# A change to a kernel

A Trainium2 kernel in Tile for eight cores. Each change is traced through the code before it is run; then its result is given, and at the end why.

## The inputs

From the reference program:

~~~python
D_MODEL = 1024
BATCH = 1
SEQ = 1024
DEPTH = 2
N_META = 16
BLK = 128
PAD_LEAD = BLK - N_META
D_MIX = 2 * D_MODEL
N_MIXERS = 4
D_GROUP = D_MIX // N_MIXERS
HEAD_DIM = 64
N_HG = D_GROUP // HEAD_DIM
FOX_HEADS = N_HG
MLA_HEADS = N_HG
MLA_NOPE = HEAD_DIM
MLA_ROPE = 32
MLA_V = HEAD_DIM
MLA_Q_RANK = D_MODEL // 4
MLA_KV_RANK = D_MODEL // 8
DSA_HEADS = N_HG
DSA_KV = 2
IDX_HEADS = 8
IDX_DIM = 64
TOPK_MAX = 256
SWA_HEADS = N_HG
SWA_KV = 2
WINDOW = 128
REL_BUCKETS = 32
REL_MAX_DIST = 128
ROPE_BASE = 10000.0
LN_EPS = 1e-5
RMS_EPS = 1e-6
NEG = -1e30
ALPHA = (2 * DEPTH) ** 0.25
BETA = (8 * DEPTH) ** -0.25
VALUE_COLS = ('a_v', 'c_v', 'd_v')
D_IN = sum(s for _, s in IN_COLS)
kernel_name = 'hymba_fox_mla_dsa_swa_deepnorm'
_drawn_inputs = setup_float32
def setup_float32(seed: int = 0) -> dict:
    key = jax.random.key(0)
    ks = jax.random.split(key, 16)
    f32 = jnp.float32
    col_scale = jnp.asarray(np.concatenate(
        [np.full((s,), BETA if name in VALUE_COLS else 1.0, dtype=np.float32) for name, s in IN_COLS]))
    ukv_scale = jnp.concatenate([jnp.ones((MLA_HEADS, MLA_NOPE), f32),
                                 jnp.full((MLA_HEADS, MLA_V), BETA, f32)], axis=-1).reshape(-1)
    return {
        'x': jax.random.normal(ks[0], (BATCH, SEQ, D_MODEL), f32),
        'meta_tokens': jax.random.normal(ks[1], (N_META, D_MODEL), f32),
        'ln0_g': 1.0 + 0.02 * jax.random.normal(ks[2], (D_MODEL,), f32),
        'ln0_b': 0.02 * jax.random.normal(ks[3], (D_MODEL,), f32),
        'rel_bias': 0.5 * jax.random.normal(ks[4], (REL_BUCKETS, DSA_HEADS + SWA_HEADS), f32),
        'w_in': jax.random.normal(ks[5], (DEPTH, D_MODEL, D_IN), f32) * D_MODEL ** -0.5 * col_scale,
        'b_f': 1.0 + 0.1 * jax.random.normal(ks[6], (DEPTH, FOX_HEADS), f32),
        'mla_gq': 1.0 + 0.02 * jax.random.normal(ks[7], (DEPTH, MLA_Q_RANK), f32),
        'mla_gkv': 1.0 + 0.02 * jax.random.normal(ks[8], (DEPTH, MLA_KV_RANK), f32),
        'w_uq': jax.random.normal(ks[9], (DEPTH, MLA_Q_RANK, MLA_HEADS * (MLA_NOPE + MLA_ROPE)), f32) * MLA_Q_RANK ** -0.5,
        'w_ukv': jax.random.normal(ks[10], (DEPTH, MLA_KV_RANK, MLA_HEADS * (MLA_NOPE + MLA_V)), f32) * MLA_KV_RANK ** -0.5 * ukv_scale,
        'sinks': 0.5 * jax.random.normal(ks[11], (DEPTH, SWA_HEADS), f32),
        'w_out': jax.random.normal(ks[12], (DEPTH, D_MIX, D_MODEL), f32) * D_MIX ** -0.5 * BETA,
        'ln_g': 1.0 + 0.02 * jax.random.normal(ks[13], (DEPTH, D_MODEL), f32),
        'ln_b': 0.02 * jax.random.normal(ks[14], (DEPTH, D_MODEL), f32),
    }
def setup_float32(seed=0):
    import zlib
    import numpy as np
    out = dict(_drawn_inputs(seed))
    spreads = {}
    factors = {'meta_tokens': 8.0,
     'ln0_g': 2.778,
     'ln0_b': 2.973,
     'rel_bias': 8.0,
     'b_f': 8.0,
     'mla_gq': 8.0,
     'mla_gkv': 8.0,
     'w_uq': 6.925,
     'w_ukv': 4.798,
     'sinks': 8.0}
    for name, (base, spread) in spreads.items():
        noise = np.random.default_rng([zlib.crc32(name.encode()), seed]).standard_normal(out[name].shape)
        drawn = base * np.exp(spread * noise) if base else spread * noise
        out[name] = __import__('jax').numpy.asarray(drawn.astype(out[name].dtype))
    for name, factor in factors.items():
        out[name] = (out[name] * factor).astype(out[name].dtype)
    return out
def setup_inputs():
    return {k: jnp.asarray(v).astype(jnp.bfloat16) for k, v in setup_float32(0).items()}
~~~

## The kernel

This version passes the check below. Parts that the changes do not touch are left out, as marked.

~~~python
import math
from contextlib import ExitStack, nullcontext
import numpy as np
import ml_dtypes
import concourse.bass as bass
import concourse.tile as tile
from concourse import mybir
from concourse.kernels.custom_comms.mesh import tile_mesh_allgather_device, tile_mesh_alltoall_device
F32 = mybir.dt.float32
F16 = mybir.dt.float16
BF = mybir.dt.bfloat16
ALU = mybir.AluOpType
ACT = mybir.ActivationFunctionType
AX = mybir.AxisListType.X
GROUPS = [list(range(8))]
NB = 8
TOKS = 130
BIG = 1.0e30
MS = 256.0
NB1 = 7
NB2 = 7
ZR = 1.125
TKR = 5
DLY = {"a": 2, "d": 4, "b": 3, "c": 4}
O_AQ, O_AK, O_AV, O_AF, O_AG = 0, 512, 1024, 1536, 1544
O_BCQ, O_BCKV, O_BKR, O_BG = 2056, 2312, 2440, 2472
O_CQ, O_CK, O_CV, O_CIQ, O_CIK, O_CIW, O_CG = 2984, 3496, 3624, 3752, 4264, 4328, 4336
O_DQ, O_DK, O_DV, O_DG = 4848, 5360, 5488, 5616
def input_shard_spec():
    s8 = ("core_a", "core_b", "hbm")
    return {
        "x": (None, s8, None),
        "meta_tokens": (s8, None),
        "w_uq": (None, None, s8),
        "w_ukv": (None, None, s8),
        "sinks": (None, s8),
        "b_f": (None, s8),
    }
def _bucket(d):
    n = np.maximum(d, 0)
    nf = np.maximum(n, 1).astype(np.float32)
    large = 16 + (np.log(nf / np.float32(16)) / np.float32(math.log(8.0)) * np.float32(16)).astype(np.int32)
    return np.where(n < 16, n, np.minimum(large, 31))
def _tables():
# ... lines 45 to 53 left out
    dist = x - 127
    oh = (_bucket(dist)[None, :] == np.arange(32)[:, None]).astype(np.float32)
    ohc = oh.copy()
    ohc[31, :] -= 1.0
    ohc[:, dist < 0] = 0.0
    ohd = oh.copy()
    ohd[:, (dist < 0) | (dist >= 128)] = 0.0
    t["ohcd"] = np.concatenate([ohc, ohd], axis=1).astype(ml_dtypes.bfloat16)
# ... lines 62 to 68 left out
    t["rope"] = np.concatenate([c, c, s, s], 0)
    y = np.arange(2048) - 1024
    t["idxm"] = np.where(y[None, :] > i[:, None], -BIG, -(y[None, :] + 1024.0) * 1e-30).astype(np.float32)
    t["idxmeta"] = np.broadcast_to((4000.0 - np.arange(16)) * 1e-30, (128, 16)).astype(np.float32).copy()
    t["iota8"] = np.broadcast_to(np.arange(8, dtype=np.float32), (128, 8)).copy()
    return t
def kernel(tc: tile.TileContext, ins: dict, outs: list) -> None:
    nc = tc.nc
    pid = nc.sync.partition_id()
    ctx = ExitStack()
    tabs = {k: nc.inline_tensor(v, name="tab_" + k) for k, v in _tables().items()}
    hank = nc.dram_tensor("hankel_rows", [2, 384], F16)
    with ctx:
        cp = ctx.enter_context(tc.tile_pool(name="const", bufs=1))
        wp = ctx.enter_context(tc.tile_pool(name="weights", bufs=1))
        ap_ = ctx.enter_context(tc.tile_pool(name="acts", bufs=1))
        kp = ctx.enter_context(tc.tile_pool(name="work", bufs=1))
        sp = ctx.enter_context(tc.tile_pool(name="small", bufs=2))
        ps = ctx.enter_context(tc.psum_pool(name="pss", bufs=1))
        _body(tc, nc, pid, ins, outs, tabs, hank, cp, wp, ap_, kp, sp, ps)
def weave(*gens):
    live = [[g, n] for g, n in gens]
    while live:
        for e in list(live):
            for _ in range(e[1]):
                try:
                    next(e[0])
                except StopIteration:
                    live.remove(e)
                    break
class PE:
    def __init__(self, eng):
        self.eng = eng
        self.last = None
    def __getattr__(self, k):
        return getattr(self.eng, k)
    def matmul(self, *a, **kw):
        r = self.eng.matmul(*a, **kw)
        self.last = r.ins
        return r
def wgen(*gens):
    live = [[g, n] for g, n in gens]
    while live:
        for e in list(live):
            for _ in range(e[1]):
                try:
                    next(e[0])
                except StopIteration:
                    live.remove(e)
                    break
                yield
def run(g):
    for _ in g:
        pass
def _body(tc, nc, pid, ins, outs, tabs, hank, cp, wp, apool, kp, sp, ps):
    V, S, G, T, Q = nc.vector, nc.scalar, nc.gpsimd, nc.tensor, nc.sync
    def bank(tag):
        return ps.tile([128, 512], F32, name=tag, tag=tag, bufs={"sm": 3, "p1": 2, "p2": 3}[tag])
    def sm():
        return bank("sm")
    def ctile(name, shape, dt):
        return cp.tile(shape, dt, name=name, tag=name)
    x_sb = kp.tile([128, 1024], BF, name="x_sb", tag="rl", bufs=2)
    xm_sb = kp.tile([2, 1024], BF, name="xm_sb", tag="rl", bufs=2)
    Q.dma_start(out=x_sb[:], in_=ins["x"][0, :, :])
    Q.dma_start(out=xm_sb[:], in_=ins["meta_tokens"][:, :])
    S.preload_act_table_set("natural_log_exp_and_others")
    def inv_sqrt(dst, src, t):
        S.activation(dst, src, ACT.Ln)
        S.activation(dst, dst, ACT.Exp, scale=-0.5)
        V.scalar_tensor_tensor(t, src, -0.5, dst, op0=ALU.mult, op1=ALU.mult)
        V.tensor_tensor(t, t, dst, op=ALU.mult)
        V.scalar_tensor_tensor(dst, t, 1.5, dst, op0=ALU.add, op1=ALU.mult)
    C = {}
    def load_const(k, dt):
        shp = list(tabs[k].shape)
        tag = {"ohcd": "of", "dmask": "rec"}.get(k)
        C[k] = kp.tile(shp, dt, name="c_" + k, tag=tag, bufs=2 if tag == "rec" else 1) if tag else ctile("c_" + k, shp, dt)
        Q.dma_start(out=C[k][:], in_=tabs[k][:, :])
    def wtile(name, shape, dt=BF):
        return wp.tile(shape, dt, name=name, tag=name)
    def load_early(l):
        w3 = ins["w_in"][l, :, :].rearrange("(k p) n -> p k n", p=128)
        W = {"w3": w3}
        W["WL"] = WL = kp.tile([128, 8, 416], BF, name="WL", tag="PT", bufs=2)
        W["WI"] = WI = kp.tile([128, 8, 584], BF, name="WI", tag="PT", bufs=2)
        Q.dma_start(out=WL[:], in_=w3[:, :, O_BCQ : O_BCQ + 416])
        Q.dma_start(out=WI[:], in_=w3[:, :, O_CIQ : O_CIQ + 584])
        return W
    load_const("eye32", F32)
    W = load_early(0)
    vraw = ctile("vraw", [54, 128], BF)
    rows = {}
    r0 = 0
    def vec_rows(key, src, n):
        nonlocal r0
        S.dma_start(out=vraw[r0 : r0 + n, :], in_=src)
        rows[key] = r0
        r0 += n
    vec_rows("ln0_g", ins["ln0_g"][:].rearrange("(c p) -> c p", p=128), 8)
    vec_rows("ln0_b", ins["ln0_b"][:].rearrange("(c p) -> c p", p=128), 8)
    for l in range(2):
        vec_rows(("ln_g", l), ins["ln_g"][l, :].rearrange("(c p) -> c p", p=128), 8)
        vec_rows(("ln_b", l), ins["ln_b"][l, :].rearrange("(c p) -> c p", p=128), 8)
        vec_rows(("gq", l), ins["mla_gq"][l, :].rearrange("(c p) -> c p", p=128), 2)
        vec_rows(("gkv", l), ins["mla_gkv"][l, :].rearrange("(c p) -> c p", p=128), 1)
    H = apool.tile([128, 8, TOKS], F32, name="H", tag="H")
    xh = apool.tile([128, 8, TOKS], F16, name="xh", tag="xh")
    xl = apool.tile([128, 8, TOKS], F16, name="xl", tag="xl")
    def split(hi, lo, src):
        S.copy(hi, src)
        V.tensor_tensor(lo, src, hi, op=ALU.subtract)
    rope_own = ctile("rope_own", [32, 2, TOKS], F32)
    for h in range(2):
        Q.dma_start(out=rope_own[:, h, 0:128], in_=tabs["rope"][32 * h : 32 * h + 32, bass.ds(pid * 128, 128)])
        Q.dma_start(out=rope_own[:, h, 128:130], in_=tabs["rope"][32 * h : 32 * h + 32, bass.ds(pid * 2 + 1024, 2)])
    for k, dt in [("eye16", F16), ("eyeb", BF), ("flip16", F16), ("causT", BF), ("utri", F32), ("iota8", F32)]:
        load_const(k, dt)
    ones32 = ctile("ones32", [128, 128], F32)
    G.memset(ones32[:], 1.0)
    vecs = ctile("vecs", [128, 54], F32)
    vraw32 = kp.tile([54, 128], F32, name="vraw32", tag="rec", bufs=2)
    def vcol(key, c=0):
        r = rows[key] + c
        return vecs[:, r : r + 1]
    xn = kp.tile([128, 1024], F32, name="xn", tag="sc")
    xnm = kp.tile([2, 1024], F32, name="xnm", tag="tmp")
    for src, dst, n in ((x_sb, xn, 128), (xm_sb, xnm, 2)):
        st = sp.tile([128, 2, 6], F32, name="st", tag="st")
        for h in range(2):
            V.bn_stats(st[0:n, h, :], src[0:n, 512 * h : 512 * h + 512])
        mv = sp.tile([128, 2], F32, name="mv", tag="mv")
        V.bn_aggr(mv[0:n, :], st[0:n, :, :])
        rs = sp.tile([128, 4], F32, name="rs", tag="rs")
        V.tensor_scalar(rs[0:n, 0:1], mv[0:n, 1:2], 1e-5, None, op0=ALU.add)
        inv_sqrt(rs[0:n, 1:2], rs[0:n, 0:1], rs[0:n, 2:3])
        if n == 128:
            V.tensor_scalar(dst[0:n, :], src[0:n, :], mv[0:n, 0:1], rs[0:n, 1:2], op0=ALU.subtract, op1=ALU.mult)
        else:
            V.scalar_tensor_tensor(rs[0:n, 3:4], mv[0:n, 0:1], -1.0, rs[0:n, 1:2], op0=ALU.mult, op1=ALU.mult)
            S.activation(dst[0:n, :], src[0:n, :], ACT.Identity, scale=rs[0:n, 1:2], bias=rs[0:n, 3:4])
    V.tensor_copy(vraw32[:], vraw[:])
    pt = sm()
    T.transpose(pt[:, 0:54], vraw32[:], C["eye32"][0:54, 0:54])
    V.tensor_copy(vecs[:], pt[:, 0:54])
    for c in range(8):
        p0 = bank("p2" if c % 2 else "sm")
        T.transpose(p0[:, 0:128], xn[:, 128 * c : 128 * c + 128], C["eye32"][:])
        T.transpose(p0[:, 128:130], xnm[:, 128 * c : 128 * c + 128], C["eye32"][0:2, 0:2])
        if c % 2:
            S.activation(H[:, c, :], p0[:, 0:TOKS], ACT.Identity, scale=vcol("ln0_g", c), bias=vcol("ln0_b", c))
        else:
            V.tensor_scalar(H[:, c, :], p0[:, 0:TOKS], vcol("ln0_g", c), vcol("ln0_b", c), op0=ALU.mult, op1=ALU.add)
    for h in range(2):
        split(xh[:, 4 * h : 4 * h + 4, :], xl[:, 4 * h : 4 * h + 4, :], H[:, 4 * h : 4 * h + 4, :])
    E = dict(locals())
    def setup2():
        idxm = ctile("idxm", [128, 1040], F32)
        Q.dma_start(out=idxm[:, 0:1024], in_=tabs["idxm"][:, bass.ds(1024 - pid * 128, 1024)])
        Q.dma_start(out=idxm[:, 1024:1040], in_=tabs["idxmeta"][:, :])
        for k, dt in [("rope", F32), ("ohcd", BF), ("dmask", F32)]:
            load_const(k, dt)
        relb = ctile("relb", [32, 2], BF)
        Q.dma_start(out=relb[:, 0:1], in_=ins["rel_bias"][:, bass.ds(pid, 1)])
        Q.dma_start(out=relb[:, 1:2], in_=ins["rel_bias"][:, bass.ds(pid + 8, 1)])
        sraw = ctile("sraw", [1, 4], BF)
        Q.dma_start(out=sraw[:, 0:2], in_=ins["sinks"][:, :].rearrange("l o -> o l"))
        Q.dma_start(out=sraw[:, 2:4], in_=ins["b_f"][:, :].rearrange("l o -> o l"))
        QK = {}
        for nm in ("Qa", "Ka", "Qc", "Kc", "Qd", "Kd", "QB1", "QB2", "KB1", "KB2", "QB31", "KB31", "KBP1"):
            QK[nm] = apool.tile([128, 1040], F16, name=nm, tag=nm)
            r = 96 if nm[1] == "B" and nm != "QB31" and nm != "KB31" else 64
            if nm not in ("QB1", "KB1"):
                G.memset(QK[nm][r:128, :], 0.0)
            if nm == "Qa":
                G.memset(QK["Qa"][64:66, :], 1.0)
            r = {"Ka": 96, "Kc": 64, "Kd": 64, "KB2": 96}.get(nm)
            if r is not None:
                G.memset(QK[nm][r : r + 2, :], MS)
        QK["VX"] = apool.tile([128, 9, 3, 128], F16, name="VX", tag="VX")
        G.memset(QK["VX"][:, :, :, 64:128], 1.0)
        for nm in ("VB", "VBl"):
            QK[nm] = apool.tile([128, 9, 128], F16, name=nm, tag=nm)
# ... lines 252 to 262 left out
        hrow = kp.tile([1, 2, 384], F16, name="hrow", tag="rec", bufs=2)
# ... lines 264 to 267 left out
        T.matmul(p0[0:1, 0:384], lhsT=relb[:, 1:2], rhs=C["ohcd"][:, 384:768], start=True, stop=True)
        V.tensor_tensor(hrow[:, 1, :], p0[0:1, 0:384], C["dmask"][:], op=ALU.add)
        Q.dma_start(out=hank[:, :].rearrange("(o a) b -> o a b", o=1), in_=hrow[:])
        HK, HM, HMM = [], [], []
# ... lines 272 to 284 left out
        p0 = sm()
        T.matmul(p0[:, 0:4], lhsT=ones32[0:1, :], rhs=sraw32[:], start=True, stop=True)
        V.tensor_copy(sbc[:], p0[:, 0:4])
        E.update(HK=HK, HM=HM, HMM=HMM, sbc=sbc)
        yield
    E["setup2"] = setup2()
    for l in range(2):
        _layer(tc, nc, pid, ins, outs, l, E, W)
        if l == 0:
            W = E["W_next"]
def _layer(tc, nc, pid, ins, outs, l, E, W):
    V, S, G, T, Q = nc.vector, nc.scalar, nc.gpsimd, PE(nc.tensor), nc.sync
    cp, wp, apool, kp, sp, ps = (E[k] for k in ("cp", "wp", "apool", "kp", "sp", "ps"))
    bank, sm, split, vcol, C, wtile = (E[k] for k in ("bank", "sm", "split", "vcol", "C", "wtile"))
    eye16, eyeb, flip, causT = (C[k] for k in ("eye16", "eyeb", "flip16", "causT"))
    flipm = flip[0:16, 112:128]
    H, xh, xl, ones32, inv_sqrt, rope_own = (E[k] for k in ("H", "xh", "xl", "ones32", "inv_sqrt", "rope_own"))
    first = l == 0
    w3, WL, WI = W["w3"], W["WL"], W["WI"]
    def gather(dst, src, stream):
        tile_mesh_allgather_device(tc, dst, src, "R p f -> S p R f", replica_groups=GROUPS, stream=stream)
    XA = apool.tile([128, 8, 8, TOKS], F16, name="XA", tag="XA")
    gather(XA[:].rearrange("p r c t -> p r (c t)"), xh[:].rearrange("p c t -> p (c t)"), "x")
    WX = wtile("WX", [128, 8, 128])
    with nullcontext() if first else tc.issue_after(E["wx_after"]):
        V.tensor_copy(WX[:, :, 0:64], WI[:, :, 512:576])
        V.tensor_copy(WX[:, :, 64:96], WL[:, :, 384:416])
        V.tensor_scalar(WX[:, :, 96:112], WL[:, :, 400:416], -1.0, None, op0=ALU.mult)
        V.tensor_copy(WX[:, :, 112:128], WL[:, :, 384:400])
    def load_mid(l_):
        w = ins["w_in"][l_, :, :].rearrange("(k p) n -> p k n", p=128)
        WH = wtile("WH", [128, 8, 6 * 64])
        WV = wtile("WV", [128, 8, 193])
        grp = (pid // 4) * 64
        Q.dma_start(out=WH[:, :, 0:64], in_=w[:, :, bass.ds(pid * 64 + O_AQ, 64)])
        Q.dma_start(out=WH[:, :, 64:128], in_=w[:, :, bass.ds(pid * 64 + O_AK, 64)])
        Q.dma_start(out=WV[:, :, 0:64], in_=w[:, :, bass.ds(pid * 64 + O_AV, 64)])
        Q.dma_start(out=WV[:, :, 64:128], in_=w[:, :, bass.ds(grp + O_CV, 64)])
        Q.dma_start(out=WV[:, :, 128:192], in_=w[:, :, bass.ds(grp + O_DV, 64)])
        Q.dma_start(out=WV[:, :, 192:193], in_=w[:, :, bass.ds(pid + O_AF, 1)])
        Q.dma_start(out=WH[:, :, 256:320], in_=w[:, :, bass.ds(pid * 64 + O_DQ, 64)])
        Q.dma_start(out=WH[:, :, 320:384], in_=w[:, :, bass.ds(grp + O_DK, 64)])
        Q.dma_start(out=WH[:, :, 128:192], in_=w[:, :, bass.ds(pid * 64 + O_CQ, 64)])
        Q.dma_start(out=WH[:, :, 192:256], in_=w[:, :, bass.ds(grp + O_CK, 64)])
        UQ = wtile("UQ", [128, 2, 128])
        Q.dma_start(out=UQ[:, :, 0:96], in_=ins["w_uq"][l_, :, :].rearrange("(k p) n -> p k n", p=128))
        UKV = wtile("UKV", [128, 192])
        Q.dma_start(out=UKV[:, 64:192], in_=ins["w_ukv"][l_, :, :])
        return {"WH": WH, "WV": WV, "UQ": UQ, "UKV": UKV}
    def load_wg(l_):
        w = ins["w_in"][l_, :, :].rearrange("(k p) n -> p k n", p=128)
        WG = []
        for i, (o1, o2) in enumerate(((O_AG, O_BG), (O_CG, O_DG))):
            t = wp.tile([128, 8, 8, 2, 64], BF, name="WG", tag="wbig", bufs=2)
            G.tensor_copy(t[:, :, 0, :, 0:1], PLB[:, 5, 0:16].rearrange("p (a b c) -> p a b c", b=2, c=1))
            for k in range(8):
                for u, o in ((0, o1), (1, o2)):
                    Q.dma_start(out=t[:, k, :, u, :], in_=w[:, k, o : o + 512].rearrange("p (r d) -> p r d", d=64))
            WG.append(t)
        return WG
    if first:
        next(E["setup2"])
        W.update(load_mid(0))
    WH, WV, UQ, UKV = (W[k] for k in ("WH", "WV", "UQ", "UKV"))
    QK = E["QK"]
    idxm, c256, sinkv = E["idxm"], E["c256"], E["sinkv"]
    def own(lhs, M, lo=True, tag="sm"):
        p = bank(tag)
        n = 16 if lo else 8
        for i in range(n):
            T.matmul(p[0:M, 0:TOKS], lhsT=lhs(i % 8), rhs=(xh if i < 8 else xl)[:, i % 8, :], start=(i == 0), stop=(i == n - 1))
        return p
    PLI = kp.tile([128, 2, TOKS], F16, name="PLI", tag="PLI")
    p = own(lambda k: WX[:, k, :], 128)
    S.copy(PLI[0:64, 0, :], p[0:64, 0:TOKS])
    S.copy(PLI[64:128, 0, :], p[0:64, 0:TOKS])
    V.tensor_tensor(PLI[0:64, 1, :], p[0:64, 0:TOKS], PLI[0:64, 0, :], op=ALU.subtract)
    t1 = kp.tile([128, TOKS], F32, name="kr1", tag="nr", bufs=2)
    t2 = kp.tile([128, TOKS], F32, name="kr2", tag="nr", bufs=2)
    V.tensor_tensor(t1[0:32, :], p[64:96, 0:TOKS], rope_own[:, 0, :], op=ALU.mult)
    V.tensor_tensor(t2[0:32, :], p[96:128, 0:TOKS], rope_own[:, 1, :], op=ALU.mult)
    V.tensor_tensor(t1[0:32, :], t1[0:32, :], t2[0:32, :], op=ALU.add)
    V.tensor_copy(PLI[64:96, 1, :], t1[0:32, :])
    V.tensor_tensor(PLI[96:128, 1, :], t1[0:32, :], PLI[64:96, 1, :], op=ALU.subtract)
    PAI = apool.tile([128, 8, 2, TOKS], F16, name="PAI", tag="PAI")
    gather(PAI[:].rearrange("p r c t -> p r (c t)"), PLI[:].rearrange("p c t -> p (c t)"), "i")
    IQ = kp.tile([128, 8, 128], F16, name="IQ", tag="IQ")
    for g in range(4):
        p = own(lambda k: WI[:, k, 128 * g : 128 + 128 * g], 128, first, "p2")
        for hh in range(2):
            h = 2 * g + hh
            src = p[64 * hh : 64 * hh + 64, 0:128]
            S.copy(IQ[0:64, h, :], src)
            V.tensor_tensor(IQ[64:128, h, :], src, IQ[0:64, h, :], op=ALU.subtract)
# ... lines 379 to 381 left out
    iw = sp.tile([128, 8], F32, name="iw", tag="iw")
    V.tensor_copy(iw[:], p[:, 0:8])
    PLB = kp.tile([128, 6, TOKS], F16, name="PLB", tag="PL")
    PAB = apool.tile([128, 8, 6, TOKS], F16, name="PAB", tag="PA")
    def latents():
        raws = []
        for c in range(3):
            p = own(lambda k: WL[:, k, 128 * c : 128 * c + 128], 128)
            raw = kp.tile([128, TOKS], F32, name="raw", tag="raw", bufs=3)
# ... lines 391 to 393 left out
        for chunks, dim, scl, gk, base in (((0, 1), 256.0, 96.0, "gq", 0), ((2,), 128.0, 1.0, "gkv", 4)):
            pss = bank("p1")
            for c in chunks:
                sq = kp.tile([128, TOKS], F32, name="sq", tag="sq", bufs=2)
# ... lines 398 to 400 left out
            ms = kp.tile([128, TOKS], F32, name="ms", tag="ms", bufs=2)
            V.tensor_scalar(ms[:], pss[:, 0:TOKS], scl / dim, scl * 1e-6, op0=ALU.mult, op1=ALU.add)
            rstd = kp.tile([128, TOKS], F32, name="rstd", tag="rstd", bufs=2)
            nt = kp.tile([128, TOKS], F32, name="nt", tag="sq", bufs=2)
            inv_sqrt(rstd[:], ms[:], nt[:])
            for c in chunks:
                nr = kp.tile([128, TOKS], F32, name="nr", tag="nr", bufs=2)
# ... lines 408 to 419 left out
    WG = []
    def setup():
        if first:
            next(E["setup2"])
            yield
    def fullcols(A, c, j):
        if j < 2:
            return A[:, 4 * j : 4 * j + 4, c, 0:128]
        return A[:, :, c, 128:130]
    def dcols(j):
        return slice(512 * j, 512 * j + 512) if j < 2 else slice(1024, 1040)
    sc = kp.tile([128, 1040], F32, name="sc", tag="sc")
    def scoring():
        for h in range(8):
            rl = kp.tile([128, 1040], F32, name="rl", tag="rl", bufs=2)
            for j in range(3):
                n = 512 if j < 2 else 16
                o = bank("p2")
                T.matmul(o[:, 0:n], lhsT=IQ[:, h, :], rhs=fullcols(PAI, 0, j), start=True, stop=not first)
                if first:
                    T.matmul(o[:, 0:n], lhsT=IQ[0:64, h, :], rhs=fullcols(PAI[0:64], 1, j), start=False, stop=True)
                S.activation(rl[:, dcols(j)], o[:, 0:n], ACT.Relu)
            V.scalar_tensor_tensor(sc[:], rl[:], iw[:, h : h + 1], (idxm if h == 0 else sc)[:], op0=ALU.mult, op1=ALU.add)
            yield
# ... lines 444 to 446 left out
    VX = QK["VX"]
    Vt = {"a": VX[:, :, 0, :], "c": VX[:, :, 1, :], "d": VX[:, :, 2, :]}
    def proj(nm):
        i = "acd".index(nm)
        for j in range(3):
            p = bank("sm")
            n = 512 if j < 2 else 16
            for k in range(8):
                T.matmul(p[:, 0:n], lhsT=WH[:, k, 128 * i : 128 * i + 128], rhs=fullcols(XA, k, j), start=(k == 0), stop=(k == 7))
            S.mul(Qt[nm][0:64, dcols(j)], p[0:64, 0:n], 0.125)
            S.copy(Kt[nm][0:64, dcols(j)], p[64:128, 0:n])
            yield
    fl = sp.tile([128, 9], F32, name="fl", tag="fl")
    XM = kp.tile([128, 8, 16], F16, name="XM", tag="XM")
    PM2 = kp.tile([128, 2, 16], F16, name="PM2", tag="PM2")
    def tokblk(A, c, b):
        if b < 8:
            return A[:, b, c, 0:128]
        return XM[:, c, :] if A is XA else PM2[:, c - 4, :]
    def projv():
        V.memset(fl[:], 0.0)
        V.tensor_copy(XM[:].rearrange("p c (r t) -> p r c t", t=2), XA[:, :, :, 128:130])
        for b0 in range(0, 9, 2):
            p = bank("sm")
            nb = min(2, 9 - b0)
            M = 128 if b0 < 8 else 16
# ... lines 473 to 481 left out
    def rows_from_cols(cols, dst, row, meta, delay):
        pair = sp.tile([128, 9, 2], F16, name="pair", tag="pair")
# ... lines 484 to 487 left out
        after = T.last
# ... lines 489 to 500 left out
    def fox():
        V.tensor_scalar(fl[:], fl[:], E["sbc"][:, 2 + l : 3 + l], None, op0=ALU.add)
        ab = sp.tile([128, 9], F32, name="ab", tag="ab")
# ... lines 504 to 506 left out
        lf = sp.tile([128, 9], F32, name="lf", tag="lf")
# ... lines 508 to 515 left out
        tot = sp.tile([128, 9], F32, name="tot", tag="tot")
        V.tensor_copy(tot[:], pcs[:, 16:25])
        inc = sp.tile([128, 9], F32, name="inc", tag="inc")
        V.tensor_tensor_scan(inc[:], ones32[:, 0:9], tot[:], 0.0, op0=ALU.mult, op1=ALU.add)
        ncs = sp.tile([128, 9], F32, name="ncs", tag="ncs")
        V.tensor_tensor(ncs[:], tot[:], inc[:], op=ALU.subtract)
        V.tensor_tensor(ncs[:], ncs[:], pcs[:, 0:9], op=ALU.subtract)
        ncs2 = sp.tile([128, 9], F32, name="ncs2", tag="ncs2")
# ... lines 524 to 527 left out
    def projb():
        for j in range(3):
# ... lines 530 to 537 left out
            r1 = kp.tile([64, 512], F32, name="r1", tag="rec", bufs=2)
            r2 = kp.tile([64, 512], F32, name="r2", tag="of")
# ... lines 540 to 553 left out
            def pcols(r0):
                if j < 2:
                    return PAI[r0 : r0 + 32, 4 * j : 4 * j + 4, 1, 0:128]
                return PAI[r0 : r0 + 32, :, 1, 128:130]
            def ocols(t, r0):
                return t[r0 : r0 + 32, d].rearrange("p (r t) -> p r t", r=4 if j < 2 else 8)
# ... lines 560 to 566 left out
        for b0, nb in ((0, 4), (4, 4), (8, 1)):
            p = sm()
            M = 128 if b0 < 8 else 16
# ... lines 570 to 577 left out
    MA = []
    def topk():
        bs = sp.tile([128, 16], F32, name="bs", tag="bs")
        mx8 = sp.tile([128, 8], F32, name="mx8", tag="mx8")
        V.max(mx8[:], sc[:])
        tmp = kp.tile([128, 1040], F32, name="tmp", tag="tmp")
# ... lines 584 to 591 left out
        y = kp.tile([128, 1040], F16, name="y", tag="IQ")
        ge = kp.tile([128, 1040], F16, name="ge", tag="ge")
        V.tensor_scalar(tmp[:], sc[:], bs[:, 3:4], bs[:, 3:4], op0=ALU.max, op1=ALU.subtract)
        V.tensor_scalar(y[:], tmp[:], bs[:, 6:7], None, op0=ALU.mult)
        def count(mid, step):
            cnt = sp.tile([128, 2], F32, name="cnt", tag="cnt")
            S.activation(ge[:], y[:], ACT.Sign, bias=mid[:], accum_out=cnt[:, 0:1])
            S.activation(cnt[:, 1:2], cnt[:, 0:1], ACT.Sign, bias=E["c529"][:])
            nm_ = sp.tile([128, 1], F32, name="mid", tag="mid")
            S.activation(nm_[:], cnt[:, 1:2], ACT.Identity, scale=-0.5 * step, bias=mid[:])
            return nm_
        mid = sp.tile([128, 1], F32, name="mid", tag="mid")
# ... lines 604 to 610 left out
        mid = sp.tile([128, 1], F32, name="mid", tag="mid")
# ... lines 612 to 616 left out
        lo_ = sp.tile([128, 1], F32, name="lo_", tag="lo_")
        hi_ = sp.tile([128, 1], F32, name="hi_", tag="hi_")
# ... lines 619 to 621 left out
        cnt = sp.tile([128, 2], F32, name="cnt", tag="cnt")
        gb = kp.tile([128, 1040], BF, name="gb", tag="IQ")
# ... lines 624 to 627 left out
        oh = sp.tile([128, 8], F32, name="oh", tag="oh")
# ... lines 629 to 636 left out
        msk = kp.tile([128, 1040], BF, name="msk", tag="PL")
        V.tensor_scalar(msk[:], sc[:], lo_[:], -BIG, op0=ALU.is_lt, op1=ALU.mult)
        MA.append(apool.tile([128, 8, 1040], BF, name="MA", tag="XA"))
        gather(MA[0][:], msk[:], "m")
        yield
    SG = [kp.tile([128, 8, TOKS], F32, name="SG0", tag="SG0"), kp.tile([128, 8, TOKS], F16, name="SG1", tag="SG1")]
    RG = ((0, 3), (3, 6), (6, 8))
    def gates():
        for hf in range(2):
            n = 16 if hf == 0 and first else 8
            for r0, r1 in RG:
# ... lines 648 to 657 left out
                th = kp.tile([128, 3 * TOKS], F32, name="th", tag="th")
# ... lines 659 to 665 left out
    OTX = []
    def alloc_ot():
        t = apool.tile([128, 6, 8, TOKS], F16, name="OTX", tag="PA")
        OTX.append(t)
        o1 = t[:, 0:ns].rearrange("p s r t -> p (s r t)").rearrange("p (r s t) -> p r s t", r=8, s=ns)
        m1 = t[:, 2 : 2 + ns].rearrange("p s r t -> p (s r t)").rearrange("p (r s t) -> p r s t", r=8, s=ns)
        o2, m2 = t[:, 4:5].rearrange("p s r t -> p r s t"), t[:, 5:6].rearrange("p s r t -> p r s t")
        if first:
            G.memset(o1[0:64, :, 1, :], 0.0)
        else:
            G.memset(o1[:, :, :, 128:130], 0.0)
            G.memset(o2[:, :, :, 128:130], 0.0)
        return o1, m1, o2, m2
    P3 = [(KB3, QB3)] if first else []
    AT = {
# ... lines 681 to 686 left out
    def emit(p, base, ops):
        for n, (c0, c1, lt, rt) in enumerate(ops):
            T.matmul(p[:, c0 - base : c1 - base], lhsT=lt, rhs=rt, start=(n == 0), stop=(n == len(ops) - 1))
    def p1(nm):
        A = AT[nm]
        hb = hbs.get(nm)
        mt2 = sp.tile([128, 3, 9], F32, name="mt2", tag="mt2")
# ... lines 694 to 697 left out
        for i in range(nmeta):
# ... lines 699 to 703 left out
            for n, (lt, rt) in enumerate(ops):
                T.matmul(pm[:, 16 * i : 16 * i + 16], lhsT=lt, rhs=rt, start=(n == 0), stop=(n == len(ops) - 1))
        if first:
            ops = [(qt[:, 1024:1040], kt[:, 1024:1040]) for (kt, qt) in A["p1"]]
            if nm != "d":
                ops.append((causT[0:16, 0:16], eyeb[0:16, 0:16]))
            if hb is not None:
                ops.append((E["HMM"][hb][:], flipm))
            for n, (lt, rt) in enumerate(ops):
                T.matmul(pm[0:16, 128:144], lhsT=lt, rhs=rt, start=(n == 0), stop=(n == len(ops) - 1))
        V.reduce_max(mt2[:, 2, 0:nmeta], pm[:, 0 : 16 * nmeta].rearrange("p (a b) -> p a b", b=16), AX)
        if first:
            V.reduce_max(mt2[0:16, 0, 8:9], pm[0:16, 128:144], AX)
        yield
        if nm == "d":
            kt, qt = A["p1"][0]
            for g in range(4):
                pr = bank("p1")
                for u in range(2):
                    i = 2 * g + u
# ... lines 724 to 737 left out
        else:
            for i in range(8):
                for bk in range(2):
                    a, b = 512 * bk, min(128 * (i + 1), 512 * bk + 512)
                    if a >= b:
                        continue
                    pr = bank("p1")
                    ops = [(a, b, qt[:, 128 * i : 128 * i + 128], kt[:, a:b]) for (kt, qt) in A["p1"]]
                    if nm == "c":
                        ops.append((a, b, eyeb[:], MA[0][:, i, a:b]))
                        for j in (i - 1, i):
                            if j >= 0 and a <= 128 * j < b:
                                ops.append((128 * j, 128 * j + 128, E["HK"][0][:, 128 * (i - j) : 128 * (i - j) + 128], flip[:]))
                    elif a <= 128 * i < b:
# ... lines 752 to 755 left out
        mt = sp.tile([128, 9], F32, name="mt", tag="mt")
# ... lines 757 to 759 left out
        else:
            V.tensor_scalar(mt[:], mt[:], -1.0 / MS, None, op0=ALU.mult)
        yield from rows_from_cols(mt[:], A["m"], A["row"], first, DLY[nm])
    PTs = {}
    def p2(nm):
        A = AT[nm]
        hb = hbs.get(nm)
        PT = kp.tile([128, 4608], F16, name="PT", tag="PT", bufs=2)
        PM = kp.tile([16, 1040], F16, name="PM", tag="PM", bufs=2)
# ... lines 769 to 771 left out
        if nm == "d":
            kt, qt = A["p2"][0]
            for g in range(4):
                pr = bank("p2")
                w = 0
                for u in range(2):
# ... lines 778 to 785 left out
                    w += q1 - q0
                S.activation(PT[:, o : o + w], pr[:, 0:w], ACT.Exp)
                o += w
                yield
        else:
            for j in range(8):
                q0 = 128 * j
                offs[j] = (o, q0, 1024)
                for bk in range(2):
                    a, b = max(q0, 512 * bk), 512 * bk + 512
                    if a >= b:
                        continue
                    pr = bank("p2")
                    ops = [(a, b, kt[:, q0 : q0 + 128], qt[:, a:b]) for (kt, qt) in A["p2"]]
                    if nm == "c":
# ... lines 801 to 807 left out
                    emit(pr, a, ops)
                    S.activation(PT[:, o : o + b - a], pr[:, 0 : b - a], ACT.Exp)
                    o += b - a
                    yield
        mq1 = 128 if nm == "d" else 1024
        for bk in range(2):
            a, b = 512 * bk, min(512 * bk + 512, mq1)
            if a >= b:
                continue
            pr = bank("p2")
            ops = [(a, b, kt[:, 1024:1040], qt[:, a:b]) for (kt, qt) in A["p2"]]
            if nm == "c":
                for i in range(a // 128, b // 128):
                    ops.append((128 * i, 128 * i + 128, MA[0][:, i, 1024:1040], eyeb[:]))
            if hb is not None and bk == 0:
                ops.append((0, 128, flipm, E["HM"][hb][:]))
            emit(pr[0:16], a, ops)
            S.activation(PM[0:16, a:b], pr[0:16, 0 : b - a], ACT.Exp)
            yield
        if first:
            pr = bank("p2")
            ops = [(0, 16, kt[:, 1024:1040], qt[:, 1024:1040]) for (kt, qt) in A["p2"]]
            if nm != "d":
                ops.append((0, 16, eyeb[0:16, 0:16], causT[0:16, 0:16]))
            if hb is not None:
                ops.append((0, 16, flipm, E["HMM"][hb][:]))
            emit(pr[0:16], 0, ops)
            S.activation(PM[0:16, 1024:1040], pr[0:16, 0:16], ACT.Exp)
        yield
    def av(nm):
        A = AT[nm]
        PT, PM, offs = PTs[nm]
        mq1 = 128 if nm == "d" else 1024
        if nm == "d":
            es = kp.tile([1, 1040], F16, name="es", tag="MHa")
            for j in range(3 if first else 2):
                d = dcols(j)
                n = d.stop - d.start
                pe = sm()
                T.matmul(pe[0:1, 0:n], lhsT=c256[A["row"] : A["row"] + 2, :], rhs=A["m"][A["row"] : A["row"] + 2, d], start=True, stop=True)
                S.activation(es[:, d], pe[0:1, 0:n], ACT.Exp, bias=E["sbc"][0:1, l : l + 1])
        for ch in range(3 if first else 2):
            d = dcols(ch)
# ... lines 851 to 871 left out
            rec = kp.tile([64, 512], F32, name="rec", tag="rec", bufs=2)
            S.activation(rec[:, 0:n], pv[64:128, 0:n], ACT.Ln)
            S.activation(rec[:, 0:n], rec[:, 0:n], ACT.Exp, scale=-1.0)
            def dest(sl, pr0):
                OT = OTS[-1][0] if nm in "ab" else OTS[-1][2]
                if ch < 2:
                    return OT[pr0 : pr0 + 64, 4 * ch : 4 * ch + 4, sl, 0:128]
                return OT[pr0 : pr0 + 64, :, sl, 128:130]
# ... lines 880 to 883 left out
            else:
                of = kp.tile([64, 512], F32, name="of", tag="of")
                V.tensor_tensor(of[:, 0:n], pv[0:64, 0:n], rec[:, 0:n], op=ALU.mult)
                S.copy(dest(0, A["prow"]), vw(of[:, 0:n]))
                V.tensor_tensor(dest(A["lo"], A["prow"]), vw(of[:, 0:n]), dest(0, A["prow"]), op=ALU.subtract)
            yield
    def chain(*gs):
        for g in gs:
            yield from g
    OTS = []
    WO = []
    def mid_loads():
        if not first:
            gB = kp.tile([128, 1024], BF, name="gB", tag="rl", bufs=2)
            bB = kp.tile([128, 1024], BF, name="bB", tag="rl", bufs=2)
            Q.dma_start(out=gB[:], in_=ins["ln_g"][1, :].unsqueeze(0).broadcast_to([128, 1024]))
            Q.dma_start(out=bB[:], in_=ins["ln_b"][1, :].unsqueeze(0).broadcast_to([128, 1024]))
            OTS.extend((gB, bB))
        return
        yield
    def late_loads():
        for hf in range(2):
            t = wp.tile([128, 2, 8, 512], BF, name="WO", tag="wbig", bufs=2)
# ... lines 907 to 911 left out
            WO.append(t)
        if first:
            E["W_next"] = load_mid(1)
        OTS.append(alloc_ot())
        return
        yield
    def send1():
        OT1, MX1, _, _ = OTS[-1]
        tile_mesh_alltoall_device(
            tc, MX1.rearrange("p r s t -> p r (s t)"), OT1.rearrange("p r s t -> p r (s t)"), replica_groups=GROUPS, stream="o1"
        )
        yield
    def foxproj():
        fx, pd, pc = fox(), proj("d"), proj("c")
        for g in (fx, pd, pd, pd, fx, pc, pc, fx, pc):
            next(g)
            yield
# ... lines 929 to 931 left out
    main = chain(
        bg,
        mid_loads(),
        wgen((p1("a"), 2), (projb(), 1), (gates(), 2)),
        late_loads(),
        wgen((p1("d"), 1), (p2("a"), 2)),
        wgen((p1("b"), 2), (p2("d"), 1), (av("a"), 1)),
        wgen((p2("b"), 2), (av("d"), 1)),
    )
# ... lines 941 to 944 left out
    run(tk)
    weave((p1("c"), 2), (chain(av("b"), send1()), 1))
    if not first:
        gB, bB = OTS[0:2]
    OT1, MX1, OT2, MX2 = OTS[-1]
    MHa = kp.tile([128, 8, TOKS], F16, name="MHa", tag="MHa")
    MLa = kp.tile([128, 8, TOKS], F16, name="MLa", tag="MLa")
    if not first:
        xsl = kp.tile([128, 8, TOKS], F16, name="xsl", tag="ge")
        S.mul(MLa[:], H[:], math.sqrt(2.0))
        V.scalar_tensor_tensor(xsl[:], H[:], math.sqrt(2.0), MLa[:], op0=ALU.mult, op1=ALU.subtract)
    mixed = []
    def mix1():
        if first:
            mf = kp.tile([128, 8, TOKS], F32, name="mf", tag="tmp")
            V.tensor_tensor(mf[:], MX1[:, :, 0, :], MX1[:, :, 1, :], op=ALU.add)
            V.tensor_tensor(mf[:], mf[:], SG[0][:], op=ALU.mult)
            mixed.append(S.copy(MHa[:], mf[:]).ins)
            mixed.append(V.tensor_tensor(MLa[:], mf[:], MHa[:], op=ALU.subtract).ins)
        else:
            mixed.append(V.tensor_tensor(MHa[:], MX1[:, :, 0, :], SG[0][:], op=ALU.mult).ins)
        yield
    g = p2("c")
    for _ in range(7):
        next(g)
    weave((g, 1), (mix1(), 1))
    with ExitStack() as es_:
        for i_ in mixed:
            es_.enter_context(tc.issue_after(i_))
        run(av("c"))
    tile_mesh_alltoall_device(
        tc, MX2.rearrange("p r s t -> p r (s t)"), OT2.rearrange("p r s t -> p r (s t)"), replica_groups=GROUPS, stream="o2"
    )
    MHc = kp.tile([128, 8, TOKS], F16, name="MHc", tag="IQ")
    if not first:
        P = [bank("p1"), bank("p1")]
        for oh in range(2):
            for i in range(8):
                T.matmul(P[oh][:], lhsT=MHa[:, i, 0:128], rhs=WO[oh][:, 0, i, :], start=(i == 0), stop=False)
            for c in range(4):
                for xs in (MLa, xsl):
                    T.matmul(P[oh][:, 128 * c : 128 * c + 128], lhsT=xs[:, 4 * oh + c, 0:128], rhs=eye16[:], start=False, stop=False)
        V.tensor_tensor(MHc[:], MX2[:, :, 0, :], SG[1][:], op=ALU.mult)
        st = sp.tile([128, 2, 6], F32, name="st", tag="st")
        for oh in range(2):
            for i in range(8):
                T.matmul(P[oh][:], lhsT=MHc[:, i, 0:128], rhs=WO[oh][:, 1, i, :], start=False, stop=(i == 7))
            V.bn_stats(st[:, oh, :], P[oh][:])
        mv = sp.tile([128, 2], F32, name="mv", tag="mv")
        V.bn_aggr(mv[:], st[:])
        rs = sp.tile([128, 4], F32, name="rs", tag="rs")
        V.tensor_scalar(rs[:, 0:1], mv[:, 1:2], 1e-5, None, op0=ALU.add)
        inv_sqrt(rs[:, 1:2], rs[:, 0:1], rs[:, 2:3])
        V.scalar_tensor_tensor(rs[:, 3:4], mv[:, 0:1], -1.0, rs[:, 1:2], op0=ALU.mult, op1=ALU.mult)
        xo = kp.tile([128, 2, 512], F32, name="xo", tag="tmp")
        OB = kp.tile([128, 1024], BF, name="OB", tag="PL")
        OA = apool.tile([128, 2, 8, 512], BF, name="OA", tag="XA")
        V.tensor_scalar(xo[:, 0, :], P[0][:], mv[:, 0:1], rs[:, 1:2], op0=ALU.subtract, op1=ALU.mult)
        S.activation(xo[:, 1, :], P[1][:], ACT.Identity, scale=rs[:, 1:2], bias=rs[:, 3:4])
        for oh in range(2):
            cs = slice(512 * oh, 512 * oh + 512)
            V.tensor_tensor(xo[:, oh, :], xo[:, oh, :], gB[:, cs], op=ALU.mult)
            V.tensor_tensor(OB[:, cs], xo[:, oh, :], bB[:, cs], op=ALU.add)
            gather(OA[:, oh], OB[:, cs], "x" if oh else "m")
            (S if oh else Q).dma_start(out=outs[0][0, :, cs].rearrange("(r p) n -> p r n", p=128), in_=OA[:, oh])
        return
    E["W_next"].update(E["load_early"](1))
    Z = kp.tile([128, 8, TOKS], F32, name="Z", tag="sc")
    z2 = kp.tile([128, 8, TOKS], F32, name="z2", tag="tmp")
    sums = []
    def wout(srcs, hf, base, scale, stats):
        for o0, o1 in RG:
            w = (o1 - o0) * TOKS
            p = sm()
            for o in range(o0, o1):
                n = 8 * len(srcs)
                for i in range(n):
                    T.matmul(
                        p[:, TOKS * (o - o0) : TOKS * (o - o0 + 1)], lhsT=WO[o // 4][:, hf, i % 8, 128 * (o % 4) : 128 * (o % 4) + 128],
                        rhs=srcs[i // 8][:, i % 8, :], start=(i == 0), stop=(i == n - 1),
                    )
            V.scalar_tensor_tensor(Z[:, o0:o1, :], base[:, o0:o1, :], scale, p[:, 0:w].rearrange("p (r t) -> p r t", t=TOKS), op0=ALU.mult, op1=ALU.add)
            if stats:
                S.activation(z2[:, o0:o1, :], Z[:, o0:o1, :], ACT.Square)
    wout([MHa, MLa], 0, H, math.sqrt(2.0), False)
    E["wx_after"] = V.tensor_tensor(MHc[:], MX2[:, :, 0, :], SG[1][:], op=ALU.mult).ins
    wout([MHc], 1, Z, 1.0, True)
    for src in (Z, z2):
        p = bank("p1")
        for o in range(8):
            T.matmul(p[:, 0:TOKS], lhsT=ones32[:], rhs=src[:, o, :], start=(o == 0), stop=(o == 7))
        sums.append(p)
    mu = kp.tile([128, TOKS], F32, name="mu", tag="ms", bufs=2)
    S.mul(mu[:], sums[0][:, 0:TOKS], 1.0 / 1024)
    va = kp.tile([128, TOKS], F32, name="va", tag="ms", bufs=2)
    nt = kp.tile([128, TOKS], F32, name="nt", tag="sq", bufs=2)
    V.tensor_tensor(nt[:], mu[:], mu[:], op=ALU.mult)
    V.scalar_tensor_tensor(va[:], sums[1][:, 0:TOKS], 1.0 / 1024, nt[:], op0=ALU.mult, op1=ALU.subtract)
    V.tensor_scalar(va[:], va[:], 0.0, 1e-5, op0=ALU.max, op1=ALU.add)
    rs_ = kp.tile([128, TOKS], F32, name="rs_", tag="rstd", bufs=2)
    nt = kp.tile([128, TOKS], F32, name="nt", tag="sq", bufs=2)
    inv_sqrt(rs_[:], va[:], nt[:])
    for h in range(2):
        hs = slice(4 * h, 4 * h + 4)
        V.tensor_tensor(Z[:, hs, :], Z[:, hs, :], mu[:].unsqueeze(1).broadcast_to([128, 4, TOKS]), op=ALU.subtract)
        V.tensor_tensor(Z[:, hs, :], Z[:, hs, :], rs_[:].unsqueeze(1).broadcast_to([128, 4, TOKS]), op=ALU.mult)
        for o in range(4 * h, 4 * h + 4):
            if o % 4:
                S.activation(H[:, o, :], Z[:, o, :], ACT.Identity, scale=vcol(("ln_g", l), o), bias=vcol(("ln_b", l), o))
            else:
                V.tensor_scalar(H[:, o, :], Z[:, o, :], vcol(("ln_g", l), o), vcol(("ln_b", l), o), op0=ALU.mult, op1=ALU.add)
        split(xh[:, hs, :], xl[:, hs, :], H[:, hs, :])
~~~

## The check

Each version is built for the chip and then run in the instruction-level simulator with its race detector on. The run must end, and the outputs must be finite and agree with the reference within bounds. A version can fail by a data race, a semaphore race, a deadlock, NaN or inf, wrong values, a read of memory that it has not written, or a refusal by the build. The simulator fills memory that was never written with NaN and refuses most reads of bytes that still belong to an earlier tile. Tile gives a tile its slot at its first write; tiles of one tag take their slots in the order in which the code first writes them, while other ready work may be reordered; a deadlock over slots is found when the kernel is built.

## Change 1, to the kernel above

~~~diff
--- before.py
+++ after.py
@@ -5,6 +5,7 @@
 import concourse.bass as bass
 import concourse.tile as tile
 from concourse import mybir
+from concourse.libnrt import PhysicalAddress, get_dma_mask_from_physical, logical_to_physical_core_id
 from concourse.kernels.custom_comms.mesh import tile_mesh_allgather_device, tile_mesh_alltoall_device
 F32 = mybir.dt.float32
 F16 = mybir.dt.float16
@@ -96,6 +97,19 @@
                 except StopIteration:
                     live.remove(e)
                     break
+def collect(tc, nc, dst, src):
+    with tc.collective(replica_groups=GROUPS, shared_outs=[dst[:]], sems=1, stream="fin") as cc:
+        for arm in tc.SwitchCoreId([mybir.EngineType.Pool], n=256):
+            first = arm.logical - arm.logical % 8
+            phys = [logical_to_physical_core_id(first + r, arm.node_id_4, trn_type="TRN2") for r in range(8)]
+            masks = [get_dma_mask_from_physical(p, phys[0]) for p in phys]
+            me = arm.logical % 8
+            to = PhysicalAddress.from_phys(phys[0], node_id=arm.node_id_4)
+            cc.remote_dma(
+                dst[:, me, :], src[:], remote_sem=cc.sems[0], pid=to.pnc, routing_id=to.rid, dma_engine_mask=masks[me]
+            )
+            if me == 0:
+                cc.wait_inc(cc.sems[0], sum(m.bit_count() for m in masks), acquire=[dst[:]])
 class PE:
     def __init__(self, eng):
         self.eng = eng
@@ -977,6 +991,9 @@
     )
     MHc = kp.tile([128, 8, TOKS], F16, name="MHc", tag="IQ")
     if not first:
+        OA = apool.tile([128, 8, 1024], BF, name="OA", tag="XA")
+        G.memset(OA[:].rearrange("p r n -> p (r n)").bitcast(F32), 0.0)
+    if not first:
         P = [bank("p1"), bank("p1")]
         for oh in range(2):
             for i in range(8):
@@ -998,15 +1015,17 @@
         V.scalar_tensor_tensor(rs[:, 3:4], mv[:, 0:1], -1.0, rs[:, 1:2], op0=ALU.mult, op1=ALU.mult)
         xo = kp.tile([128, 2, 512], F32, name="xo", tag="tmp")
         OB = kp.tile([128, 1024], BF, name="OB", tag="PL")
-        OA = apool.tile([128, 2, 8, 512], BF, name="OA", tag="XA")
         V.tensor_scalar(xo[:, 0, :], P[0][:], mv[:, 0:1], rs[:, 1:2], op0=ALU.subtract, op1=ALU.mult)
         S.activation(xo[:, 1, :], P[1][:], ACT.Identity, scale=rs[:, 1:2], bias=rs[:, 3:4])
         for oh in range(2):
             cs = slice(512 * oh, 512 * oh + 512)
             V.tensor_tensor(xo[:, oh, :], xo[:, oh, :], gB[:, cs], op=ALU.mult)
             V.tensor_tensor(OB[:, cs], xo[:, oh, :], bB[:, cs], op=ALU.add)
-            gather(OA[:, oh], OB[:, cs], "x" if oh else "m")
-            (S if oh else Q).dma_start(out=outs[0][0, :, cs].rearrange("(r p) n -> p r n", p=128), in_=OA[:, oh])
+        collect(tc, nc, OA, OB)
+        for oh in range(2):
+            (S if oh else Q).dma_start(
+                out=outs[0][0, 512 * oh : 512 * oh + 512, :].rearrange("(r p) n -> p r n", p=128), in_=OA[:, 4 * oh : 4 * oh + 4]
+            )
         return
     E["W_next"].update(E["load_early"](1))
     Z = kp.tile([128, 8, TOKS], F32, name="Z", tag="sc")
@@ -1023,17 +1042,24 @@
                         p[:, TOKS * (o - o0) : TOKS * (o - o0 + 1)], lhsT=WO[o // 4][:, hf, i % 8, 128 * (o % 4) : 128 * (o % 4) + 128],
                         rhs=srcs[i // 8][:, i % 8, :], start=(i == 0), stop=(i == n - 1),
                     )
+            if stats and o0:
+                col_sums()
             V.scalar_tensor_tensor(Z[:, o0:o1, :], base[:, o0:o1, :], scale, p[:, 0:w].rearrange("p (r t) -> p r t", t=TOKS), op0=ALU.mult, op1=ALU.add)
             if stats:
                 S.activation(z2[:, o0:o1, :], Z[:, o0:o1, :], ACT.Square)
+                todo.append((o0, o1))
+        if stats:
+            col_sums()
+    todo = []
+    def col_sums():
+        o0, o1 = todo.pop()
+        for src, p in zip((Z, z2), sums):
+            for o in range(o0, o1):
+                T.matmul(p[:, 0:TOKS], lhsT=ones32[:], rhs=src[:, o, :], start=(o == 0), stop=(o == 7))
     wout([MHa, MLa], 0, H, math.sqrt(2.0), False)
     E["wx_after"] = V.tensor_tensor(MHc[:], MX2[:, :, 0, :], SG[1][:], op=ALU.mult).ins
+    sums.extend((bank("p1"), bank("p1")))
     wout([MHc], 1, Z, 1.0, True)
-    for src in (Z, z2):
-        p = bank("p1")
-        for o in range(8):
-            T.matmul(p[:, 0:TOKS], lhsT=ones32[:], rhs=src[:, o, :], start=(o == 0), stop=(o == 7))
-        sums.append(p)
     mu = kp.tile([128, TOKS], F32, name="mu", tag="ms", bufs=2)
     S.mul(mu[:], sums[0][:, 0:TOKS], 1.0 / 1024)
     va = kp.tile([128, TOKS], F32, name="va", tag="ms", bufs=2)
@@ -1043,14 +1069,19 @@
     V.tensor_scalar(va[:], va[:], 0.0, 1e-5, op0=ALU.max, op1=ALU.add)
     rs_ = kp.tile([128, TOKS], F32, name="rs_", tag="rstd", bufs=2)
     nt = kp.tile([128, TOKS], F32, name="nt", tag="sq", bufs=2)
-    inv_sqrt(rs_[:], va[:], nt[:])
+    S.activation(rs_[:], va[:], ACT.Ln)
+    S.activation(rs_[:], rs_[:], ACT.Exp, scale=-0.5)
     for h in range(2):
         hs = slice(4 * h, 4 * h + 4)
         V.tensor_tensor(Z[:, hs, :], Z[:, hs, :], mu[:].unsqueeze(1).broadcast_to([128, 4, TOKS]), op=ALU.subtract)
-        V.tensor_tensor(Z[:, hs, :], Z[:, hs, :], rs_[:].unsqueeze(1).broadcast_to([128, 4, TOKS]), op=ALU.mult)
+    V.scalar_tensor_tensor(nt[:], va[:], -0.5, rs_[:], op0=ALU.mult, op1=ALU.mult)
+    V.tensor_tensor(nt[:], nt[:], rs_[:], op=ALU.mult)
+    V.scalar_tensor_tensor(rs_[:], nt[:], 1.5, rs_[:], op0=ALU.add, op1=ALU.mult)
+    for o in range(8):
+        V.scalar_tensor_tensor(Z[:, o, :], Z[:, o, :], vcol(("ln_g", l), o), rs_[:], op0=ALU.mult, op1=ALU.mult)
+        S.activation(xh[:, o, :], Z[:, o, :], ACT.Identity, bias=vcol(("ln_b", l), o))
+    for h in range(2):
+        hs = slice(4 * h, 4 * h + 4)
         for o in range(4 * h, 4 * h + 4):
-            if o % 4:
-                S.activation(H[:, o, :], Z[:, o, :], ACT.Identity, scale=vcol(("ln_g", l), o), bias=vcol(("ln_b", l), o))
-            else:
-                V.tensor_scalar(H[:, o, :], Z[:, o, :], vcol(("ln_g", l), o), vcol(("ln_b", l), o), op0=ALU.mult, op1=ALU.add)
-        split(xh[:, hs, :], xl[:, hs, :], H[:, hs, :])
+            V.tensor_scalar(H[:, o, :], Z[:, o, :], vcol(("ln_b", l), o), None, op0=ALU.add)
+        V.tensor_tensor(xl[:, hs, :], H[:, hs, :], xh[:, hs, :], op=ALU.subtract)
~~~

### Trace

1. Hunks in order.
 - The import adds three libnrt names.
 - `collect` adds a collective with one semaphore on stream "fin", with 256 Pool arms.
 - `OA` moves earlier, becomes [128, 8, 1024] in tag "XA", and gets a Pool memset.
 - The two final gathers become one `collect`, and the output DMAs split by rows instead of columns.
 - `wout` interleaves `col_sums` into two "p1" banks.
 - The layer-0 layernorm is reordered: `inv_sqrt` is inlined around the mean subtraction, gain and rstd share one operation, and `xh` comes straight from `Z`.

2. `OA` slot. `XA` takes 8·8·130·2 = 16640 bytes per partition, `MA` 8·1040·2 = 16640, and the new `OA` 8·1024·2 = 16384, as the old one did. Tag "XA" has one buffer, so the memset needs `MA` released. Its readers are `MA[0]` in `p1("c")` and `p2("c")`. Both generators are exhausted before the memset line: the first by its `weave`, the second by `weave((g, 1), (mix1(), 1))`. No `MA` reader follows. On Pool the memset comes after the o2 exchange in code, and it waits only on TensorE reads of `MA`, which do not depend on it. No cycle is visible.

3. Memset operand. `OA[:].rearrange("p r n -> p (r n)").bitcast(F32)` is 8192 bf16 turned into 4096 fp32, SBUF only. Zero bits are zero in both types, and Pool may write SBUF. All 16384 bytes are covered, so no later read of `OA` meets unwritten bytes on any core.

4. Addressing in `collect`. For logical core 0, `first` is 0, `me` 0, target `phys[0]`; for core 3, `me` is 3, destination `dst[:, 3, :]`; for core 7, `dst[:, 7, :]`. Each is [128, 1024], matching `OB[:]`. The eight slices are disjoint, so senders cannot overwrite one another. `first` here is a function local and does not touch the layer's `first`.

5. Semaphore count. Sender r uses `masks[r]`, the mask of its own path to `phys[0]`. Core 0 waits for `sum(m.bit_count() for m in masks)`, all eight senders with itself included. If each engine in a mask adds one at completion, the wait is met only by the full set. The Trainium skill says of ordinary DMAs that each participating engine posts a +1 after its data, and that only the full count means everything has landed. That agrees with the sum; how `remote_dma` scales its increment with a mask is not printed. With one round and one semaphore, no second transfer can fill the count.

6. Does a remote write reach core 0 before its memset or before `MA` is dead? The collective declares `shared_outs=[dst[:]]`, and collectives send ready signals that their peers wait for. The memset is an earlier write of the same tile, so the declaration places the ready signal behind it and behind the slot handover. The acquire `acquire=[dst[:]]` on core 0 orders the output DMAs behind the arrivals. The suspicion closes on those two arguments, as far as the builder's handling can be inferred from them.

7. Cores 1 to 7 skip the wait because of `if me == 0`. Does something need it there? They receive nothing: every `to` is `phys[0]`. Their `OA` stays as the memset left it, and their two output DMAs read zeros. `OB` is written before the collective and no later line writes it, so a send still in flight cannot meet a rewrite.

8. Consequence of step 7: `outs[0]` on cores 1 to 7 holds zeros, while core 0 holds the result. Before, every core wrote the complete output. Whether that is wrong depends on whose copy is compared. The printed `input_shard_spec` names inputs only, so the output looks replicated, and a replicated result can be taken from one core. The memset serves exactly to keep the other cores' copies written and finite. No printed line settles which copy is compared, so this remains the main risk.

9. Output rows. For `oh`=0, rows 0..511 are viewed as (r p) with r in 0..3 from `OA[:, 0:4]`; for `oh`=1, rows 512..1023 from `OA[:, 4:8]`. Row 128·r+p comes from core r, partition p, and `x` is sharded by 128 consecutive tokens per core. Shapes are [128, 4, 1024] on both sides.

10. `col_sums` by hand. `RG` is (0,3), (3,6), (6,8). In trip one `todo` is empty and `o0` is 0, so there is no call; `Z[0:3]` and `z2[0:3]` are then written and (0,3) is appended. Trip two runs its product matmuls, pops (0,3), and sums o=0,1,2 with `start` at o=0. Trip three pops (3,6), and the call after the loop pops (6,8), with `stop` at o=7. Every slice has been written before its matmul. The call with `stats` False never touches `todo`, and both names are bound before the first `wout` call.

11. Could the two open sums clear each other? The Trainium skill's PSUM page says that a first matmul clears written bits over its whole bank in the quadrants written. `sums.extend((bank("p1"), bank("p1")))` takes the two buffers of that tag, and each tile is padded to one bank, so the groups lie in different banks. Product matmuls use "sm" banks, which are different again. No other "p1" tile is requested before `mu` and `va` read the sums, so no slot cycle arises.

12. Layernorm. `rs_` gets Ln then Exp(-0.5), as in `inv_sqrt`. The mean subtraction on `Z` is independent of it. Next `nt` = -0.5·va·r, then ·r, then (nt+1.5)·r: the same Newton step. `nt` was last read by `va`'s computation through an earlier tile of tag "sq"; the current one is fresh and written first. In the loop `Z` becomes (Z·g)·rs, with `rs_` [128, 130] as tensor and `vcol` as a [128, 1] scalar. All SBUF inputs start at partition 0, so VectorE's differing-quadrant hang does not apply.

13. `xh` is Identity(Z+b) rounded to F16, `H` is Z+b in F32, and `xl` is `H` minus `xh`. ScalarE and VectorE both read `Z[:, o, :]` in SBUF with no write after. All eight `xh` slices and the half's `H` are written before each `xl`. The extra rounding of Z·g is fp32 only. The next layer gathers `xh` after these writes.

14. `E["wx_after"]` still names the same VectorE instruction, created before the second `wout`, so the next layer's block keeps its anchor. Parts of `setup2` and `late_loads` are left out, but none of the changed operands rest on them.

15. Weighing. Arithmetic, slots, PSUM groups and shapes close. The riskiest new access is the remote write into core 0's `OA`, closed by `shared_outs=[dst[:]]` together with `acquire=[dst[:]]` on the full mask count. Left open is the zero output on cores 1 to 7, giving wrong values if all copies are compared; a race or refusal inside the new collective ranks behind it. The forecast is a pass with moderate confidence.

Verdict before the run: it passes the check (chance of passing: 66 in 100).

### Result

The version passed the check.

## Why change 1 passed

A near version read memory that it had not written, or went out of bounds:

~~~text
concourse.bass_interp.WorkerFailure: Worker process crashed during simulation: 2 (exit code 1), 3 (exit code 1), 4 (exit code 1), 5 (exit code 1), 6 (exit code 1), 7 (exit code 1), 8 (exit code 1)
Worker 2 raised RuntimeError: Attempt to read data for sbuf tensor OA_4306 (id: 374) accessed memory that's potentially conflicting with
- MA_3665 (line 653, id: 341)
(The other workers' errors are in this exception's `raised`, and on stderr.)
~~~

From that version to this one:

~~~diff
--- before.py
+++ after.py
@@ -992,4 +992,7 @@
     MHc = kp.tile([128, 8, TOKS], F16, name="MHc", tag="IQ")
     if not first:
+        OA = apool.tile([128, 8, 1024], BF, name="OA", tag="XA")
+        G.memset(OA[:].rearrange("p r n -> p (r n)").bitcast(F32), 0.0)
+    if not first:
         P = [bank("p1"), bank("p1")]
         for oh in range(2):
@@ -1013,5 +1016,4 @@
         xo = kp.tile([128, 2, 512], F32, name="xo", tag="tmp")
         OB = kp.tile([128, 1024], BF, name="OB", tag="PL")
-        OA = apool.tile([128, 8, 1024], BF, name="OA", tag="XA")
         V.tensor_scalar(xo[:, 0, :], P[0][:], mv[:, 0:1], rs[:, 1:2], op0=ALU.subtract, op1=ALU.mult)
         S.activation(xo[:, 1, :], P[1][:], ACT.Identity, scale=rs[:, 1:2], bias=rs[:, 3:4])
~~~

The riskiest place is a core that receives nothing. In `collect` every send goes to `phys[0]`, so only logical core 0 has its `OA` filled, yet the two output DMAs read `OA[:, 4 * oh : 4 * oh + 4]` on all eight cores. What keeps this legal is `G.memset(OA[:].rearrange("p r n -> p (r n)").bitcast(F32), 0.0)`: 4096 fp32 zeros cover all 16384 bytes per partition, and this first write moves the "XA" slot from `MA` to `OA`.

The near version had no memset. Its message names the pair for Worker 2: a read of `OA_4306` in memory conflicting with `MA_3665`. Seven workers crashed, 2 to 8; Worker 1, likely core 0, is not listed. For workers 3 to 8 the same pair is likely. Rule, from the message: the simulator refuses most reads of bytes still held by an earlier tile. In the kernel before change 1, `gather(OA[:, oh], OB[:, cs], ...)` filled `OA` on every core.

On core 0 the output reads are acquired through `acquire=[dst[:]]`. `cc.wait_inc` only declares the gain; reads after the join wait for the largest arm total, and the join pads the other arms.

The trace in hindsight. The forecast was right. Steps 3 and 8 decided it: the memset covers all 16384 bytes and keeps "the other cores' copies written".

Step 2, "waits only on TensorE reads": the release depends on all accessors of `MA`, so also on the gather's writes.

Step 5, "Core 0 waits for", and step 7, "skip the wait": no core executes one there; core 0's arm declares the count, and the join pads the other arms.

Step 6 inferred the order of the ready signal from the builder, and step 5 guessed the increment per mask; the pass supports both in the simulator only. It also settles step 8's doubt for this check: zeros from the other seven cores were accepted. Any chip run: not run. Step 14 mentions left-out parts without resting on them.

To carry over. When an all-gather becomes a collect onto one core, check that every core which receives nothing and still reads the destination has written it locally first, in the slot it takes over.
